# A change to a kernel

A Trainium2 kernel in Tile. Each change is traced through the code before it is run; then its result is given, and at the end why.

## The inputs

From the reference program:

~~~python
D_MODEL = 1024
BATCH = 1
SEQ = 512
DEPTH = 1
ROPE_THETA = 500000.0
POS_OFFSET_MAX = 4096
MLA_HEADS = 8
MLA_NOPE = 64
MLA_ROPE = 32
MLA_V = 64
Q_LORA = 256
KV_LORA = 128
ATTN_QBLOCK = 128
MOBA_HEADS = 8
MOBA_HD = 64
MOBA_ROT = MOBA_HD // 4
MOBA_BLOCK = 256
MOBA_TOPK = 3
MOBA_QCHUNK = 128
MIX_WIDTH = MLA_HEADS * MLA_V + MOBA_HEADS * MOBA_HD
IN_COLS = Q_LORA + KV_LORA + MLA_ROPE + 3 * MOBA_HEADS * MOBA_HD
N_EXPERTS = 32
MOE_TOPK = 4
D_FF = 1024
SWIGLU_LIMIT = 7.0
SWIGLU_ALPHA = 1.702
MOE_BLOCK = 128
DN_ALPHA = (2.0 * DEPTH) ** 0.25
DN_BETA = (8.0 * DEPTH) ** -0.25
kernel_name = 'hymba_mla_moba_gptoss_deepnorm'
~~~

The reference program's inputs, by name, type and shape:

~~~text
x: float32 [1, 512, 1024]
positions: int32 [1, 512]
w_in: float32 [1, 1024, 1952]
q_a_norm: float32 [1, 256]
w_q_b: float32 [1, 256, 768]
kv_a_norm: float32 [1, 128]
w_kv_b: float32 [1, 128, 1024]
w_o: float32 [1, 1024, 1024]
ln1_g: float32 [1, 1024]
ln1_b: float32 [1, 1024]
w_router: float32 [1, 1024, 32]
b_router: float32 [1, 32]
w_gate: float32 [1, 32, 1024, 1024]
b_gate: float32 [1, 32, 1024]
w_up: float32 [1, 32, 1024, 1024]
b_up: float32 [1, 32, 1024]
w_down: float32 [1, 32, 1024, 1024]
b_down: float32 [1, 32, 1024]
ln2_g: float32 [1, 1024]
ln2_b: float32 [1, 1024]
~~~

## The kernel

This version passes the check below. Parts that the changes do not touch are left out, as marked.

~~~python
import math
from contextlib import ExitStack
import numpy as np
import concourse.bass as bass
import concourse.tile as tile
from concourse import mybir
from concourse._compat import with_exitstack
F32 = mybir.dt.float32
F32R = mybir.dt.float32r
BF16 = mybir.dt.bfloat16
I32 = mybir.dt.int32
AF = mybir.ActivationFunctionType
ALU = mybir.AluOpType
AX = mybir.AxisListType
PSUM = bass.MemoryType.PSUM
DRAM = bass.MemoryType.DRAM
P = 128
T = 512
NT = T // P
D = 1024
KD = D // P
E = 32
FF = 1024
DN_ALPHA = 2.0 ** 0.25
NLARGE = 16
NFIX = 1
NEG = -1.0e30
NBMAX = 64
RANK_OF_STEP = [0, 1]
# ... lines 30 to 32 left out
LARGE = [r < NLARGE for r in RANK_OF_STEP]
# ... lines 34 to 43 left out
    put("iota", np.tile(np.arange(T)[None, :], (P, 1)))
# ... lines 45 to 55 left out
    put("keyrow", np.tile(key[None, :], (P, 1)))
# ... lines 57 to 64 left out
    put("seqrow", np.tile(seq[None, :], (P, 1)))
    put("iodup", np.tile(np.concatenate([np.arange(64)] * 2 + [np.arange(64, 96)] * 4)[None, :], (P, 1)))
    put("j64", np.tile((64.0 * np.arange(8))[None, :], (P, 1)))
# ... lines 68 to 74 left out
    return np.ascontiguousarray(a.astype(ml_dtypes.bfloat16))
CONSTB = _const_bf16()
@with_exitstack
def kernel_body(ctx: ExitStack, tc: tile.TileContext, a: dict, out: bass.AP, dbg=None):
    nc = tc.nc
# ... lines 80 to 111 stand in the diff
        return cst[:, o:o + n]
    post = cp.tile([P, NT], I32, name="post")
# ... lines 114 to 122 stand in the diff
        if c1 == 4:
            nc.sync.dma_start(posb_i, a["positions"].partition_broadcast(P))
            nc.sync.dma_start(post, a["pos_tok"])
            nc.sync.dma_start(cst, a["consts"])
    nc.sync.dma_start(wQ, a["wB"][0])
# ... lines 128 to 132 left out
    ident = C("ident")
    V.memset(epst[:, 0:1], 1e-6)
    V.memset(epst[:, 1:2], 1e-5)
    pp = ctx.enter_context(tc.tile_pool(name="pp", bufs=8, space=PSUM))
    def bank(name):
        return pp.tile([P, 512], F32, tag="b", name=name)
# ... lines 139 to 148 left out
    def proj_k(ps, k, h, l, n, ts_=range(NT)):
# ... lines 150 to 160 left out
        for dst, sh, off in ((sn, 0.0, 0.0), (cn, 0.25, math.pi / 2)):
# ... lines 162 to 177 left out
    def trig():
        V.tensor_copy(posf, post)
        V.tensor_tensor(ang, posf.unsqueeze(2).to_broadcast([P, NT, 24]),
                        C("invrow").unsqueeze(1).to_broadcast([P, NT, 24]), ALU.mult)
# ... lines 182 to 189 stand in the diff
    tq = trig()
    for k in range(KD):
        S.copy(xh[:, k, :], xT[:, k, :])
        V.tensor_tensor(xl[:, k, :], xT[:, k, :], xh[:, k, :].bitcast(F32), ALU.subtract)
        h, l = wsplit(wA[:, k, :], 416, f"A{k}")
# ... lines 195 to 199 left out
    class Proj:
# ... lines 201 to 216 left out
        def gen(self):
            for ci in range(3):
                ps = [bank(f"pj{ci}{t}") for t in range(NT)]
                for k in range(KD):
# ... lines 221 to 230 left out
                    if self.pend and k >= 2:
                        self.pend.pop(0)()
                    if k < KD - 1:
                        yield
# ... lines 235 to 242 stand in the diff
                S.copy(vmo[:, t, :], ps)
                return
            tok = pB.tile([P, 512], F32, tag="tok", name=f"tok{ci}_{t}", bufs=4)
            S.activation(tok, ps, AF.Copy, scale=0.125 if ci == 0 else 1.0)
            tv = tok.rearrange("p (h d) -> p h d", h=8)
            u = pB.tile([P, 8, 2, 8], F32, tag="ropu", name=f"ru{ci}_{t}")
# ... lines 249 to 274 left out
    for _ in tq:
        pass
    for dst in sins:
# ... lines 278 to 315 left out
    for h in range(8):
        if h % 2 == 0:
            ps = bank(f"pkn{h}")
            PE.matmul(ps, wkvb[:, h * 64:h * 64 + P], latT[:, 2, :], start=True, stop=True)
            V.tensor_copy(kmT[0:64, h, :], ps[0:64])
            S.copy(kmT[0:64, h + 1, :], ps[64:128])
        ps = bank(f"pqm{h}")
# ... lines 323 to 329 stand in the diff
        pj.adv(1)
    while pj.left > 2 * KD * 2:
        pj.adv(1)
    pj.adv(1)
    for t in range(NT):
        ps = bank(f"pvm{t}")
# ... lines 336 to 340 left out
    class Unit:
# ... lines 342 to 348 left out
        def scores(self):
            pr, i, n, pool, tg = self.pr, self.i, self.n, self.pool, self.tg
# ... lines 351 to 418 left out
    def mix_step():
# ... lines 420 to 423 left out
        if k == 0:
            mixps[t] = [bank(f"mx{t}{h}") for h in range(2)]
        ps = mixps[t]
        ts_ = slice(t * P, (t + 1) * P)
        last = t == NT - 1
        if last and k >= 4:
            mix_pos[0] = KD * NT
# ... lines 431 to 437 stand in the diff
                mix_done.add(t)
        return True
    def mix_to(n):
        while mix_pos[0] < n and mix_step():
            pass
# ... lines 443 to 453 left out
    accp = ctx.enter_context(tc.tile_pool(name="accp", bufs=1))
    acc = accp.tile([P, NT, D], F32, name="acc")
    RT = accp.tile([P, NT, 5, E], BF16, name="RT")
    PG = accp.tile([P, NT, 2 * E], F32, name="PG")
    TTr = accp.tile([P, T], F32R, name="TT")
    TT = TTr.bitcast(F32)
    psel = accp.tile([96, E], BF16, name="psel")
    ordi = accp.tile([1, E], I32, name="ordi")
    nbi = accp.tile([1, 1], I32, name="nbi")
    cnt = accp.tile([P, E + 1], F32, name="cnt")
    rank = accp.tile([P, 1], F32, name="rank")
    capc = accp.tile([P, 1], F32, name="capc")
    nbc = accp.tile([P, 1], F32, name="nbc")
    b3 = accp.tile([96, 2, FF], BF16, name="b3")
    br = accp.tile([P, E], F32, name="br")
    maskd = accp.tile([P, NT, 4, E], BF16, name="maskd")
    pg = accp.tile([P, NT, 4, E], F32, name="pg")
# ... lines 471 to 490 stand in the diff
        bs = bst[i]
        S.copy(b3[:, i], bs)
        V.tensor_tensor(bs[32:64], bs[32:64], b3[32:64, i], ALU.subtract)
        V.tensor_tensor(bs[64:96], bs[64:96], b3[64:96, i], ALU.subtract)
        yield
        S.copy(b3[32:64, i], bs[32:64])
        S.copy(b3[64:96, i], bs[64:96])
        yield
# ... lines 499 to 521 stand in the diff
            yield
        z = acc[:, t, :]
        x1 = p2.tile([P, D], F32, tag="x1", name=f"x1_{t}")
        yield from layer_norm(z, x1, lng, t, p2)
        nc.sync.dma_start(x1d[t * P:(t + 1) * P, :], x1)
        if "x1" in dbg:
            nc.sync.dma_start(dbg["x1"][t * P:(t + 1) * P, :], x1)
        x1T = p2.tile([P, KD, P], F32, tag="x1T", name=f"x1T{t}")
# ... lines 530 to 544 left out
        S.activation(z, x1, AF.Copy, scale=DN_ALPHA)
# ... lines 546 to 556 left out
        tsn = p2.tile([P, 2], F32, tag="ts", name=f"ts{t}")
        ts, nv0 = tsn[:, 0:1], tsn[:, 1:2]
# ... lines 559 to 567 left out
        V.tensor_reduce(maskd[:, t, 0, :], eq.rearrange("p k e -> p e k"), AX.X, ALU.max)
        V.tensor_copy(maskd[:, t, 1:4, :], maskd[:, t, 0:1, :].to_broadcast([P, 3, E]))
        yield
        ppx = bank(f"ppx{t}")
        PE.matmul(ppx[:, 0:E], ustrb, maskd[:, t, 0, :], start=True, stop=(t == 0))
        for t2 in range(t):
# ... lines 574 to 579 stand in the diff
        V.tensor_reduce(pg[:, t, 0, :], eq.rearrange("p k e -> p e k"), AX.X, ALU.add)
        V.tensor_copy(pg[:, t, 1:3, :], pg[:, t, 0:1, :].to_broadcast([P, 2, E]))
        yield
# ... lines 583 to 664 stand in the diff
    def ps_gu(name):
        return bank(name)
    def ps_tr(name):
        return bank(name).rearrange("p (a b) -> p a b", a=4)
    def ps_cb(name):
        return [bank(f"{name}c{c}") for c in range(2)]
    bd3 = p3.tile([96, D], F32R, name="bd3")
    Y = [p3.tile([P, 2, 512], F32R, name=f"Y{i}") for i in range(2)]
# ... lines 673 to 715 stand in the diff
        xv = xg.rearrange("n (p k) -> n k p", k=KD)
        for h in range(2):
            pt = ps_tr(f"pxg{n}{h}")
            for j in range(4):
                PE.transpose(pt[:, j, 0:Cn], xv[0:Cn, 4 * h + j, :], ident[0:Cn, 0:Cn])
            S.copy(xgT[:, 4 * h:4 * h + 4, 0:Cn], pt[:, :, 0:Cn])
        return xgT
    def mat64(ps, xt, w, sel, brow, rot=0, ks=range(KD)):
# ... lines 724 to 739 stand in the diff
                PE.matmul(o[32 * c:32 * c + 32, :], sel.to_broadcast([96, 32]), brow[:, c * 256:(c + 1) * 256],
                          start=False, stop=True)
    def matd32(ps, ht, wd, lam):
# ... lines 743 to 749 stand in the diff
        sg = p3.tile([P, 512], F32, tag="sg", name=f"sg{n}")[:, 0:N]
        V.tensor_scalar(g, pgt, 7.0, None, ALU.min)
        S.activation(sg, g, AF.Sigmoid, scale=1.702)
        return g, sg
    def swi_g2(g, sg):
        V.tensor_tensor(g, g, sg, ALU.mult)
    def swi_u(n, g, pup, N):
        u = p3.tile([P, 512], F32, tag="sg", name=f"u{n}") if N == 512 else \
            p3.tile([P, N], F32, tag=f"u{N}", name=f"u{n}")
        V.tensor_scalar(u, pup, 7.0, -7.0, ALU.min, ALU.max)
        V.scalar_tensor_tensor(u, u, 1.0, g, ALU.add, ALU.mult)
        return u
    class Combine:
        def __init__(self, pair, grp, t, first):
            self.pair, self.grp, self.t, self.first = pair, grp, t, first
        def prep(self):
            ts_ = slice(self.t * P, (self.t + 1) * P)
            self.ohp = p3.tile([P, 2, P], F32R, tag="ohp", name=f"ohp{self.pair}_{self.t}")
            for c in range(2):
                V.tensor_scalar(self.ohp[:, c, :], iota[:, ts_], ip[:, c:c + 1], None, ALU.is_equal)
            if self.grp is not None:
                self.ohz = p3.tile([P, 4, P], F32R, tag="ohz", name=f"ohz{self.pair}_{self.t}")
                for q in range(4):
                    V.tensor_scalar(self.ohz[:, q, :], iota[:, ts_], iz[:, q:q + 1], None, ALU.is_equal)
        def mm(self):
            ts_ = slice(self.t * P, (self.t + 1) * P)
            self.cb = cb = ps_cb(f"cb{self.pair}_{self.t}")
            if self.first:
                for c in range(2):
                    PE.matmul(cb[c], TTr[0:96, ts_], bd3[:, c * 512:(c + 1) * 512], start=True, stop=False)
            for c in range(2):
                for pi in range(2):
                    PE.matmul(cb[c], self.ohp[:, c, :], Y[pi][:, c, :],
                              start=(not self.first and pi == 0), stop=(self.grp is None and pi == 1))
            if self.grp is not None:
                for q in range(4):
                    for pi in range(2):
                        PE.matmul(cb[q // 2][:, (q % 2) * 256:(q % 2 + 1) * 256], self.ohz[:, q, :],
                                  Z[pi][:, q, :], start=False, stop=(pi == 1 and q % 2 == 1))
        def add(self):
            for c in range(2):
                av = acc[:, self.t, c * 512:(c + 1) * 512]
                V.tensor_tensor(av, av, self.cb[c], ALU.add)
    def combine_single(n, t):
        cb = ps_cb(f"cs{n}_{t}")
# ... lines 795 to 816 stand in the diff
        for j in range(4):
            PE.transpose(pt[:, j, :], h[:, j * P:(j + 1) * P], ident)
        S.copy(hT.rearrange("p (c j) n -> p c j n", c=2), pt.rearrange("p j (c n) -> p c j n", c=2))
        return hT
    nop2 = lambda: None
    def step_small(n, par, xt, sel, wg, wu, wd, ix, gt, cbs, pre=nop2, mid=nop2):
        if cbs:
            cbs[0].prep()
        pre()
        pg_ = ps_gu(f"pg{n}")
        mat64(pg_, xt, wg, sel, b3[:, 0, :])
        g, sg = swi_g1(n, pg_, 512)
        mid()
        if cbs:
            cbs[0].mm()
            cbs[1].prep()
            cbs[0].add()
            cbs[1].mm()
        swi_g2(g, sg)
        if cbs:
            cbs[2].prep()
            cbs[1].add()
        pu_ = ps_gu(f"pu{n}")
        mat64(pu_, xt, wu, sel, b3[:, 1, :])
        h = swi_u(n, g, pu_, 512)
        if cbs:
            cbs[2].mm()
            cbs[3].prep()
        hT = transpose_h(n, h)
        if cbs:
            cbs[2].add()
            cbs[3].mm()
# ... lines 849 to 862 stand in the diff
        pu_ = ps_gu(f"pu{n}")
        mat64(pu_, xt, wu, sel, b3[:, 1, :])
        swi_g2(gz, sgz)
        h = swi_u(n, g, pu_, 512)
        puz = ps_gu(f"puz{n}")
# ... lines 868 to 873 stand in the diff
        hT3 = p3.tile([P, KD, 32], F32, tag="hT3", name=f"hT3{n}")
        pt = ps_tr(f"pht3{n}")
        for j in range(2):
            PE.transpose(pt[:, j, :], h32[:, j * P:(j + 1) * P], ident)
# ... lines 878 to 884 stand in the diff
            r = slice(32 * c, 32 * c + 32)
            q = (c - lam) % 4
            S.activation(Z[0][r, q, :], pd2[r, 0:256], AF.Copy, scale=gt[r, 1:2])
# ... lines 888 to 896 stand in the diff
        cum = ob[:, 1280:1281]
        cue = ob[:, 1281:1282]
        nb_ = ob[0:32, 1284:1285]
        us = ob[0:32, 1408:1536].rearrange("p (a e) -> p a e", a=4)
        on = ob[0:32, 1700:1700 + P]
# ... lines 902 to 905 left out
        px = ps_tr("ovc").rearrange("p a b -> p (a b)")
# ... lines 907 to 916 left out
        ps = ps_tr("ovs").rearrange("p a b -> p (a b)")
# ... lines 918 to 920 left out
        V.tensor_scalar(t2, ind, C("eid"), None, ALU.mult)
# ... lines 922 to 936 left out
        with tc.For_i(0, nv, 1) as i:
            row = p3.tile([P, 10], F32, name="ovrow")
            nc.sync.dma_start(row, tbd[bass.ds(i, 1)].rearrange("o p f -> p (o f)"))
            ei = p3.tile([1, 1], I32, name="ovei")
# ... lines 941 to 947 stand in the diff
            gr_ = p3.tile([P, NT], F32, name="ovgr")
            V.tensor_copy(rt[:, :, 0], RT[:, :, 0, 0])
            V.tensor_copy(rt[:, :, 1], RT[:, :, 1, 0])
            V.tensor_copy(rt[:, :, 2], row[:, 4:8])
            V.tensor_tensor(gr_, row[:, 4:8], rt[:, :, 2], ALU.subtract)
            V.tensor_copy(rt[:, :, 3], gr_)
            V.tensor_tensor(gr_, gr_, rt[:, :, 3], ALU.subtract)
# ... lines 955 to 968 stand in the diff
        return route(s, oh, lambda t: RT[:, t, :, s], LARGE[s])
    lam_of, nl = {}, 0
    for s in range(E):
# ... lines 972 to 1032 stand in the diff
    x2 = np.asarray(x)[0]
    wi = np.asarray(w_in)[0].reshape(KD, P, 1952).transpose(1, 0, 2)
    wq = np.asarray(w_q_b)[0].reshape(2, P, 8, 96).transpose(1, 0, 2, 3)
    rope = wq[..., 64:]
    wqb = np.concatenate([wq[..., :64], rope, rope[..., 16:], rope[..., :16]], -1).reshape(P, 2, 1024)
    wkv = np.asarray(w_kv_b)[0].reshape(P, 8, 128)
    wkvb = np.concatenate([wkv[..., :64].reshape(P, 512), wkv[..., 64:].reshape(P, 512)], -1)
# ... lines 1040 to 1075 left out
~~~

## The check

Each version is built for the chip and then run in the instruction-level simulator with its race detector on. The run must end, and the outputs must be finite and agree with the reference within bounds. A version can fail by a data race, a semaphore race, a deadlock, NaN or inf, wrong values, a read of memory that it has not written, or a refusal by the build. The simulator fills memory that was never written with NaN and refuses most reads of bytes that still belong to an earlier tile. Tile gives a tile its slot at its first write; tiles of one tag take their slots in the order in which the code first writes them, while other ready work may be reordered; a deadlock over slots is found when the kernel is built.

## Change 1, to the kernel above

~~~diff
--- before.py
+++ after.py
@@ -80,32 +80,25 @@
     dbg = dbg or {}
     V, S, G, PE = nc.vector, nc.scalar, nc.gpsimd, nc.tensor
     cp = ctx.enter_context(tc.tile_pool(name="cp", bufs=1))
-    ring = ctx.enter_context(tc.tile_pool(name="ring", bufs=4))
+    ring = ctx.enter_context(tc.tile_pool(name="ring", bufs=8))
     dr = ctx.enter_context(tc.tile_pool(name="dr", bufs=1, space=DRAM))
     def rtile(name, dt=F32):
-        return ring.tile([P, 8192], dt, tag="ring", name=name)
+        return ring.tile([P, 4096], dt, tag="ring", name=name)
     NW = CONST.shape[1]
     x1d = dr.tile([T, D], F32, name="x1d")
-    rx = rtile("rx", F32R)
-    rm = rtile("rm")
-    rw1 = rtile("rw1")
-    rw0 = rtile("rw0")
-    xh = rx[:, 0:4096].rearrange("p (k t) -> p k t", k=KD)
-    xl = rx[:, 4096:8192].rearrange("p (k t) -> p k t", k=KD)
-    xT = rm[:, 0:4096].rearrange("p (k t) -> p k t", k=KD)
-    wA = rw0[:, 0:3328].rearrange("p (k c) -> p k c", k=KD)
-    wQ = rw0[:, 3328:7424].rearrange("p (k c) -> p k c", k=KD)
-    wK = rw1[:, 0:4096].rearrange("p (k c) -> p k c", k=KD)
-    wV = rw1[:, 4096:8192].rearrange("p (k c) -> p k c", k=KD)
-    wqb = rw1[:, 4096:6144].rearrange("p (k c) -> p k c", k=2)
-    wkvb = rw1[:, 6144:7168]
-    qmT = rm[:, 0:4096].rearrange("p (h t) -> p h t", h=8)
-    kmT = rm[:, 4096:8192].rearrange("p (h t) -> p h t", h=8)
-    vml = rw0[:, 5376:7424].rearrange("p (j t) -> p j t", j=4)
-    wo = rw1.rearrange("p (k c) -> p k c", k=KD)
-    pb0 = rw0[:, 2048:3072].rearrange("p (s c) -> p s c", s=2)
-    PTb = [rw0[:, 1024 * i:1024 * i + 1024].rearrange("p (s c) -> p s c", s=2) for i in range(2)]
-    attnT = rw0[:, 3328:7424].rearrange("p (k t) -> p k t", k=KD)
+    hxh, hxl = rtile("hxh", F32R), rtile("hxl", F32R)
+    hq, hk, hwk, hwv, hat, hpt = (rtile(n) for n in ("hq", "hk", "hwk", "hwv", "hat", "hpt"))
+    def k8(ap):
+        return ap.rearrange("p (k t) -> p k t", k=KD)
+    xh, xl, xT, wQ, wK, wV, attnT, qmT, kmT = (k8(t_) for t_ in (hxh, hxl, hq, hat, hwk, hwv, hat, hq, hk))
+    wA = hpt[:, 0:3328].rearrange("p (k c) -> p k c", k=KD)
+    wqb = hwv[:, 0:2048].rearrange("p (k c) -> p k c", k=2)
+    wkvb = hwv[:, 2048:3072]
+    vml = hat[:, 2048:4096].rearrange("p (j t) -> p j t", j=4)
+    wo = [t_.rearrange("p (k c) -> p k c", k=4) for t_ in (hwk, hwv)]
+    PTb = [hpt[:, 1024 * i:1024 * i + 1024].rearrange("p (s c) -> p s c", s=2) for i in range(2)]
+    pb0 = hpt[:, 2048:3072].rearrange("p (s c) -> p s c", s=2)
+    oh0 = hpt[:, 3072:3584].bitcast(BF16).rearrange("p (t c) -> p t c", t=NT)
     cst = cp.tile([P, NW], F32, name="cst")
     def C(name):
         o, n = _C[name]
@@ -114,9 +107,11 @@
     gT = cp.tile([P, 3], F32, name="gT")
     cstb = cp.tile([P, 4, P], BF16, name="cstb")
     identb, cmaskb, ustrb, onesb = (cstb[:, i, :] for i in range(4))
-    epst = cp.tile([P, 2], F32, name="epst")
+    epst = cp.tile([P, 3], F32, name="epst")
+    dumm = epst[:, 2:3]
+    tokc = cp.tile([P, NT, 2], BF16, name="tokc")
     ms = ctx.enter_context(tc.manual_schedule())
-    posb_i = rm[:, 4096:4608].bitcast(I32)
+    posb_i = hk[:, 0:512].bitcast(I32)
     for c0, c1 in ((0, 1), (1, 2), (2, 4), (4, 6), (6, 8)):
         nc.sync.dma_start(xT[:, c0:c1], a["xT"][:, c0:c1])
         nc.sync.dma_start(wA[:, c0:c1], a["wA"][:, c0:c1])
@@ -182,8 +177,8 @@
         yield from sincos(ang, nb0, cs[:, 1], cs[:, 0])
         V.tensor_scalar(angT, posb_i, C("invT"), None, ALU.mult)
         yield from sincos(angT, nbT, sinT, cosT)
-    angT = rm[:, 4608:5120]
-    nbT = rm[:, 5120:5632]
+    angT = hk[:, 512:1024]
+    nbT = hk[:, 1024:1536]
     sinT = pB.tile([P, T], F32, name="sinT")
     cosT = pB.tile([P, T], F32, name="cosT")
     pjA = [bank(f"pjA{t}") for t in range(NT)]
@@ -235,8 +230,7 @@
                 for t in range(NT):
                     self.evac(ci, t, ps[t])
                 if ci:
-                    ks = slice(4 * ci - 4, 4 * ci)
-                    nc.sync.dma_start(wo[:, ks, :], a["w_o"].rearrange("p (k c) -> p k c", k=KD)[:, ks, :])
+                    nc.sync.dma_start(wo[ci - 1], a["w_o"][:, 4096 * (ci - 1):4096 * ci])
                 yield
         def evac(self, ci, t, ps):
             if ci == 2:
@@ -323,7 +317,7 @@
         for k in range(2):
             PE.matmul(ps, wqv[:, k, h, :], latT[:, k, :], start=(k == 0), stop=(k == 1))
         S.copy(qmT[0:64, h, :], ps[0:64])
-        qrt = rw0[:, 512 * (h % 4):512 * (h % 4) + 512]
+        qrt = hpt[:, 512 * (h % 4):512 * (h % 4) + 512]
         V.tensor_tensor(qmT[64:96, h, :], ps[64:96], cosT[64:96], ALU.mult)
         V.tensor_tensor(qrt[64:96], ps[96:128], sinT[96:128], ALU.mult)
         G.tensor_tensor(qmT[64:96, h, :], qmT[64:96, h, :], qrt[64:96], ALU.add)
@@ -431,7 +425,7 @@
         for h in range(2):
             hs = slice(512 * h, 512 * h + 512)
             for kk in range(4, KD) if last and k >= 4 else (k,):
-                PE.matmul(ps[h], attnT[:, kk, ts_], wo[:, kk, hs], start=(kk == 0), stop=(kk == KD - 1))
+                PE.matmul(ps[h], attnT[:, kk, ts_], wo[kk // 4][:, kk % 4, hs], start=(kk == 0), stop=(kk == KD - 1))
             if k == KD - 1 or (last and k >= 4):
                 z = acc[:, t, :]
                 V.scalar_tensor_tensor(z[:, hs], z[:, hs], DN_ALPHA, ps[h], ALU.mult, ALU.add)
@@ -471,20 +465,28 @@
     p2 = tc.alloc_tile_pool(name="p2", bufs=1)
     lng = p2.tile([P, 2, D], F32, name="lng")
     wr = p2.tile([P, KD, E], F32, name="wr")
-    bst = [p2.tile([96, D], F32, tag=tg, name=f"bst{i}") for i, tg in enumerate(("x1T", "x1"))]
+    bst = [acc[0:96, 2 + i, :] for i in range(2)]
     for i, nm_ in enumerate(("b_gate", "b_up")):
         for r in range(3):
             nc.sync.dma_start(bst[i][32 * r:32 * r + 32, :], a[nm_])
-    for t in range(NT):
+    def load_acc(t):
         nc.sync.dma_start(acc[:, t, :], a["x"][t * P:(t + 1) * P, :])
+    load_acc(0)
     nc.sync.dma_start(lng[:, 0, :], a["ln1_g"].partition_broadcast(P))
     nc.sync.dma_start(lng[:, 1, :], a["ln1_b"].partition_broadcast(P))
     nc.sync.dma_start(wr, a["w_router"])
     nc.sync.dma_start(br, a["b_router"].partition_broadcast(P))
-    def wload(src, e, name):
-        w = rtile(name)
-        nc.sync.dma_start(w, src[e].rearrange("o (p k) f -> p (o k f)", p=P))
-        return w.rearrange("p (k f) -> p k f", k=KD)
+    load_acc(1)
+    def wload(src, e, name, nchunk=1):
+        sv = src[e].rearrange("o (p k) f -> p (o k f)", p=P)
+        ts = []
+        for h in range(2):
+            w = rtile(f"{name}{h}")
+            n = 4096 // nchunk
+            for c in range(nchunk):
+                nc.sync.dma_start(w[:, n * c:n * c + n], sv[:, 4096 * h + n * c:4096 * h + n * c + n])
+            ts.append(w.rearrange("p (k f) -> p k f", k=4))
+        return ts
     e0 = bass.ds(0, 1)
     early = [wload(a["w_gate"], e0, "wg0"), wload(a["w_up"], e0, "wu0")]
     def bias_prep(i):
@@ -499,23 +501,24 @@
         V.tensor_tensor(bs[64:96], bs[64:96], b3[64:96, i], ALU.subtract)
         S.copy(b3[64:96, i], bs[64:96])
         yield
-    def layer_norm(z, dst, gb, t, pool, eng=None):
+    def layer_norm(z, dst, gb, t, pool):
         st = pool.tile([P, 2, 6], F32, tag="lnst", name=f"lnst{t}", bufs=2)
         mv = pool.tile([P, 2], F32, tag="lnmv", name=f"lnmv{t}", bufs=2)
-        nb = pool.tile([P, 2], F32, tag="lnnb", name=f"lnnb{t}", bufs=2)
+        nb = pool.tile([P, 1], F32, tag="lnnb", name=f"lnnb{t}", bufs=2)
         for h in range(2):
             V.bn_stats(st[:, h, :], z[:, h * 512:(h + 1) * 512])
         V.bn_aggr(mv, st)
-        S.activation(nb[:, 0:1], mv[:, 1:2], AF.Sqrt, scale=1.0, bias=epst[:, 1:2])
-        V.reciprocal(nb[:, 0:1], nb[:, 0:1])
-        V.tensor_scalar(nb[:, 1:2], mv[:, 0:1], nb[:, 0:1], -1.0, ALU.mult, ALU.mult)
+        S.activation(nb, mv[:, 1:2], AF.Sqrt, scale=1.0, bias=epst[:, 1:2])
+        for h in range(2):
+            hs = slice(512 * h, 512 * h + 512)
+            V.scalar_tensor_tensor(dst[:, hs], z[:, hs], mv[:, 0:1], gb[:, 0, hs], ALU.subtract, ALU.mult)
+            if h == 0:
+                V.reciprocal(nb, nb)
         yield
         for h in range(2):
             hs = slice(512 * h, 512 * h + 512)
-            S.activation(dst[:, hs], z[:, hs], AF.Identity, scale=nb[:, 0:1], bias=nb[:, 1:2])
-            V.tensor_tensor(dst[:, hs], dst[:, hs], gb[:, 0, hs], ALU.mult)
-            (eng or V).tensor_tensor(dst[:, hs], dst[:, hs], gb[:, 1, hs], ALU.add)
-            yield
+            V.scalar_tensor_tensor(dst[:, hs], dst[:, hs], nb, gb[:, 1, hs], ALU.mult, ALU.add)
+        yield
     iota = C("iota")
     def gen_ln(t):
         while t not in mix_done:
@@ -574,6 +577,7 @@
             PE.matmul(ppx[:, 0:E], onesb, maskd[:, t2, 0, :], start=False, stop=(t2 == t - 1))
         V.scalar_tensor_tensor(pg[:, t, 3, :], ppx[:, 0:E], 1.0, maskd[:, t, 0, :], ALU.add, ALU.mult)
         V.tensor_scalar(pg[:, t, 3, :], pg[:, t, 3, :], -1.0, None, ALU.add)
+        V.tensor_scalar(oh0[:, t, :], C("iodup"), pg[:, t, 3, 0:1], None, ALU.is_equal)
         V.reciprocal(ts, ts)
         V.tensor_scalar(tv, tv, ts, None, ALU.mult)
         V.tensor_tensor(eq, eq, tv.unsqueeze(2).to_broadcast([P, 4, E]), ALU.mult)
@@ -583,82 +587,39 @@
     def chain(*gs):
         for g in gs:
             yield from g
-    lnq = chain(bias_prep(0), bias_prep(1), gen_ln(0), gen_ln(1), gen_ln(2), gen_ln(3))
+    lnq = chain(gen_ln(0), gen_ln(1), gen_ln(2), gen_ln(3))
+    bq = chain(bias_prep(0), bias_prep(1))
     def cfill(u, w):
         if u is None:
+            next(lnq, None)
+            next(lnq, None)
             return
         q = 2 * (u.pr - 4) + w
         mix_to(8 * u.i - 5 + q + 1)
-        if u.i > 1 or q >= 2:
+        if u.i == 1:
+            if q >= 2:
+                next(bq, None)
+            if q == 7:
+                for _ in bq:
+                    pass
+                load_acc(2)
+                load_acc(3)
+        next(lnq, None)
+        if u.i == 3 and q >= 4:
             next(lnq, None)
     run_units([Unit(pr, i, p2) for i in range(1, NT) for pr in range(4, 8)], cfill, True)
+    S.activation(dumm, epst[:, 0:1], AF.Sqrt)
     if "attnT" in dbg:
         nc.sync.dma_start(dbg["attnT"], attnT)
     mix_to(KD * NT)
     early.append(wload(a["w_down"], e0, "wd0"))
+    tk = C("tokid")
+    G.tensor_copy(tokc[:, :, 0], tk[:, 0:NT])
+    G.tensor_copy(tokc[:, :, 1], tk[:, NT:])
+    G.tensor_copy(RT[:, :, 0, :], tk[:, 0:NT].unsqueeze(2).to_broadcast([P, NT, E]))
+    G.tensor_copy(RT[:, :, 1, :], tk[:, NT:].unsqueeze(2).to_broadcast([P, NT, E]))
     for _ in lnq:
         pass
-    scr = p2.tile([P, D], F32, tag="x1T", name="scr")
-    scr_off = [0]
-    def sct(n, rows=P):
-        o = scr_off[0]
-        scr_off[0] += n
-        return scr[0:rows, o:o + n]
-    pc = bank("pc")
-    for t in range(NT):
-        PE.matmul(pc[:, 0:E], onesb, maskd[:, t, 0, :], start=(t == 0), stop=(t == NT - 1))
-    for t in range(NT):
-        PE.matmul(pc[:, E:E + 1], maskd[:, t].rearrange("p a e -> p (a e)"), onesb[:, 0:1],
-                  start=(t == 0), stop=(t == NT - 1))
-    V.tensor_copy(cnt, pc[:, 0:E + 1])
-    krow = sct(E)
-    kcol = sct(1)
-    V.scalar_tensor_tensor(krow, cnt[:, 0:E], 32.0, C("keyrow"), ALU.mult, ALU.add)
-    V.scalar_tensor_tensor(kcol, cnt[:, E:E + 1], 32.0, C("keycol"), ALU.mult, ALU.add)
-    ptt = bank("ptt")
-    for t in range(NT):
-        PE.transpose(ptt[:, t * P:(t + 1) * P], pg[:, t].rearrange("p a e -> p (a e)"), ident)
-    S.copy(TTr, ptt)
-    V.tensor_tensor(TTr[64:96], ptt[64:96], TT[64:96], ALU.subtract)
-    gtj = sct(E)
-    V.tensor_scalar(gtj, krow, kcol, None, ALU.is_gt)
-    V.tensor_reduce(rank, gtj, AX.X, ALU.add)
-    pbk = sct(2 * E)
-    pcol = sct(E, E)
-    V.tensor_scalar(pbk, C("seqblk"), rank, None, ALU.is_equal)
-    V.tensor_scalar(pcol, C("seqrow")[0:E], rank[0:E], None, ALU.is_equal)
-    V.tensor_scalar(psel, C("seqrow")[0:96], rank[0:96], None, ALU.is_equal)
-    ppg = bank("ppg").rearrange("p (t c) -> p t c", t=NT)[:, :, 0:2 * E]
-    for t in range(NT):
-        PE.matmul(ppg[:, t, :], TT[:, t * P:(t + 1) * P], pbk, start=True, stop=True)
-    po = bank("po")
-    PE.matmul(po[0:1, 0:E], C("eid")[0:E, :], pcol, start=True, stop=True)
-    tk = C("tokid")
-    G.tensor_copy(RT[:, :, 0, :], tk[:, 0:NT].unsqueeze(2).to_broadcast([P, NT, E]))
-    G.tensor_copy(RT[:, :, 1, :], tk[:, NT:].unsqueeze(2).to_broadcast([P, NT, E]))
-    V.tensor_copy(PG, ppg)
-    gs = PG[:, :, E:2 * E]
-    gr = sct(NT * E).rearrange("p (t e) -> p t e", e=E)
-    V.tensor_copy(RT[:, :, 2, :], gs)
-    V.tensor_tensor(gr, gs, RT[:, :, 2, :], ALU.subtract)
-    V.tensor_copy(RT[:, :, 3, :], gr)
-    V.tensor_tensor(gr, gr, RT[:, :, 3, :], ALU.subtract)
-    V.tensor_copy(RT[:, :, 4, :], gr)
-    late = []
-    def late_prep():
-        V.tensor_scalar(capc, rank, float(NLARGE), 32.0, ALU.is_lt, ALU.mult)
-        V.tensor_scalar(capc, capc, 64.0, None, ALU.add)
-        ov = sct(1)
-        V.tensor_tensor(ov, cnt[:, E:E + 1], capc, ALU.subtract)
-        nbj = sct(8)
-        V.tensor_scalar(nbj, C("j64"), ov, None, ALU.is_lt)
-        V.tensor_reduce(nbc, nbj, AX.X, ALU.add)
-        nbb = sct(1, E).bitcast(BF16)[:, 0:1]
-        V.tensor_copy(nbb, nbc[0:E])
-        pn = bank("pn")
-        PE.matmul(pn[0:1, 0:1], nbb, onesb[0:E, 0:1], start=True, stop=True)
-        V.tensor_copy(nbi, pn[0:1, 0:1])
-    late_prep()
     p2.release()
     pE.release()
     p3 = ctx.enter_context(tc.tile_pool(name="p3", bufs=1))
@@ -673,43 +634,56 @@
     Z = [p3.tile([P, 4, 256], F32R, name=f"Z{i}") for i in range(2)]
     ip = p3.tile([P, 2], F32, name="ip")
     iz = p3.tile([P, 4], F32, name="iz")
-    def bdown_prep():
+    Yo = [z_.rearrange("p a b -> p (a b)").rearrange("p (a b) -> p a b", a=2) for z_ in Z]
+    ipo = iz[:, 0:2]
+    def bdown_load():
+        bds = []
         for h, tag in enumerate(("g512", "sg")):
+            b = p3.tile([P, 512], F32, tag=tag, name=f"bds{h}")[0:96]
+            for r in range(3):
+                nc.sync.dma_start(b[32 * r:32 * r + 32], a["b_down"][:, 512 * h:512 * h + 512])
+            bds.append(b)
+        return bds
+    def bdown_prep(bds):
+        for h in range(2):
             hs = slice(512 * h, 512 * h + 512)
-            bds = p3.tile([P, 512], F32, tag=tag, name=f"bds{h}")[0:96]
-            for r in range(3):
-                nc.sync.dma_start(bds[32 * r:32 * r + 32], a["b_down"][:, hs])
-            S.copy(bd3[:, hs], bds)
-            V.tensor_tensor(bd3[32:64, hs], bds[32:64], bd3[32:64, hs].bitcast(F32), ALU.subtract)
+            S.copy(bd3[:, hs], bds[h])
+            V.tensor_tensor(bd3[32:64, hs], bds[h][32:64], bd3[32:64, hs].bitcast(F32), ALU.subtract)
     def route_oh(n, posc, large):
         No = 256 if large else 128
         oh = p3.tile([P, NT, 256], BF16, tag="oh", name=f"oh{n}")
         V.tensor_tensor(oh[:, :, 0:No], C("iodup")[:, 0:No].unsqueeze(1).to_broadcast([P, NT, No]),
                         posc.to_broadcast([P, NT, No]), ALU.is_equal)
         return oh
-    def route(n, oh, rhs_t, large):
-        Cn = 96 if large else 64
-        px = ps_tr(f"px{n}").rearrange("p a b -> p (a b)")
-        for t in range(NT):
-            PE.matmul(px[:, 0:5], oh[:, t, 0:128], rhs_t(t), start=(t == 0), stop=(t == NT - 1))
-        if large:
-            for t in range(NT):
-                PE.matmul(px[:, 8:13], oh[:, t, 128:256], rhs_t(t), start=(t == 0), stop=(t == NT - 1))
-        nx = 2 if large else 1
+    def route_tiles(n):
         xs = p3.tile([P, 2, 8], F32, tag="xs", name=f"xs{n}", bufs=3)
         ix = p3.tile([P, 2], F32, tag="ix", name=f"ix{n}", bufs=4)
         gt = p3.tile([P, 2], F32, tag="gt", name=f"gt{n}", bufs=4)
         ii = p3.tile([96, 1], I32, tag="ii", name=f"ii{n}", bufs=3)
-        V.tensor_copy(xs[:, 0:nx, 0:5], px[:, 0:16].rearrange("p (a b) -> p a b", a=2)[:, 0:nx, 0:5])
-        V.tensor_tensor(ix[:, 0:nx], xs[:, 0:nx, 0], xs[:, 0:nx, 1], ALU.add)
-        V.tensor_reduce(gt[:, 0:nx], xs[:, 0:nx, 2:5], AX.X, ALU.add)
+        return xs, ix, gt, ii
+    def route_mm(px, oh, rhs_t, large, n):
+        for c in range(2 if large else 1):
+            for t in range(NT):
+                PE.matmul(px[:, 8 * c:8 * c + n], oh[:, t, 128 * c:128 * c + 128], rhs_t(t),
+                          start=(t == 0), stop=(t == NT - 1))
+    def gather(n, ii, ix, large):
+        Cn = 96 if large else 64
         V.tensor_copy(ii[0:64], ix[0:64, 0:1])
         if large:
             V.tensor_copy(ii[64:96], ix[64:96, 1:2])
         xg = p3.tile([96, D], F32, tag="xg", name=f"xg{n}")
         G.indirect_dma_start(out=xg[0:Cn], out_offset=None, in_=x1d,
                              in_offset=bass.IndirectOffsetOnAxis(ap=ii[0:Cn], axis=0))
-        return xg, ix, gt
+        return xg
+    def route(n, oh, rhs_t, large):
+        px = ps_tr(f"px{n}").rearrange("p a b -> p (a b)")
+        route_mm(px, oh, rhs_t, large, 5)
+        nx = 2 if large else 1
+        xs, ix, gt, ii = route_tiles(n)
+        V.tensor_copy(xs[:, 0:nx, 0:5], px[:, 0:16].rearrange("p (a b) -> p a b", a=2)[:, 0:nx, 0:5])
+        V.tensor_tensor(ix[:, 0:nx], xs[:, 0:nx, 0], xs[:, 0:nx, 1], ALU.add)
+        V.tensor_reduce(gt[:, 0:nx], xs[:, 0:nx, 2:5], AX.X, ALU.add)
+        return gather(n, ii, ix, large), ix, gt
     def load_x(n, xg, large):
         Cn = 96 if large else 64
         xgT = p3.tile([P, KD, 96], F32, tag="xgT", name=f"xgT{n}", bufs=2)
@@ -724,16 +698,16 @@
         for k in ks:
             for c in range(2):
                 hf = c ^ rot
-                PE.matmul(ps[64 * c:64 * c + 64, :], xt[:, k, 0:64], w[:, k, hf * 512:(hf + 1) * 512],
+                PE.matmul(ps[64 * c:64 * c + 64, :], xt[:, k, 0:64], w[k // 4][:, k % 4, hf * 512:(hf + 1) * 512],
                           start=(k == 0), stop=(k == KD - 1 and brow is None))
-        if brow is not None:
+        if brow is not None and ks[-1] == KD - 1:
             for c in range(2):
                 PE.matmul(ps[64 * c:64 * c + 64, :], sel.to_broadcast([96, 64]), brow[:, c * 512:(c + 1) * 512],
                           start=False, stop=True)
     def mat32(o, xt, w, sel, brow, ks=range(KD)):
         for k in ks:
             for c in range(4):
-                PE.matmul(o[32 * c:32 * c + 32, :], xt[:, k, 64:96], w[:, k, c * 256:(c + 1) * 256],
+                PE.matmul(o[32 * c:32 * c + 32, :], xt[:, k, 64:96], w[k // 4][:, k % 4, c * 256:(c + 1) * 256],
                           start=(k == 0), stop=False)
         if ks[-1] == KD - 1:
             for c in range(4):
@@ -743,7 +717,7 @@
         for k in range(KD):
             for c in range(4):
                 q = (c - lam) % 4
-                PE.matmul(ps[32 * c:32 * c + 32, 0:256], ht[:, k, :], wd[:, k, q * 256:(q + 1) * 256],
+                PE.matmul(ps[32 * c:32 * c + 32, 0:256], ht[:, k, :], wd[k // 4][:, k % 4, q * 256:(q + 1) * 256],
                           start=(k == 0), stop=(k == KD - 1))
     def swi_g1(n, pgt, N):
         g = p3.tile([P, N], F32, tag=f"g{N}", name=f"g{n}")
@@ -795,22 +769,22 @@
         ts_ = slice(t * P, (t + 1) * P)
         ohp = p3.tile([P, 2, P], F32R, tag="ohp", name=f"ohs{n}_{t}", bufs=1)
         for c in range(2):
-            V.tensor_scalar(ohp[:, c, :], iota[:, ts_], ip[:, c:c + 1], None, ALU.is_equal)
+            V.tensor_scalar(ohp[:, c, :], iota[:, ts_], ipo[:, c:c + 1], None, ALU.is_equal)
         for c in range(2):
             r = slice(64 * c, 64 * c + 64)
             for pi in range(2):
-                PE.matmul(cb[c], ohp[r, c, :], Y[pi][r, c, :], start=(pi == 0), stop=(pi == 1))
+                PE.matmul(cb[c], ohp[r, c, :], Yo[pi][r, c, :], start=(pi == 0), stop=(pi == 1))
         for c in range(2):
             av = acc[:, t, c * 512:(c + 1) * 512]
             V.tensor_tensor(av, av, cb[c], ALU.add)
-    def emit_y(pd, ix, gt, par):
+    def emit_y(pd, ix, gt, par, Yt, ipt):
         for c in range(2):
             r = slice(64 * c, 64 * c + 64)
             hf = c ^ par
-            S.activation(Y[0][r, hf, :], pd[r], AF.Copy, scale=gt[r, 0:1])
-            V.scalar_tensor_tensor(Y[1][r, hf, :], pd[r], gt[r, 0:1], Y[0][r, hf, :].bitcast(F32),
+            S.activation(Yt[0][r, hf, :], pd[r], AF.Copy, scale=gt[r, 0:1])
+            V.scalar_tensor_tensor(Yt[1][r, hf, :], pd[r], gt[r, 0:1], Yt[0][r, hf, :].bitcast(F32),
                                    ALU.mult, ALU.subtract)
-            V.tensor_copy(ip[r, hf:hf + 1], ix[r, 0:1])
+            V.tensor_copy(ipt[r, hf:hf + 1], ix[r, 0:1])
     def transpose_h(n, h):
         hT = p3.tile([P, KD, 64], F32, tag="hT", name=f"hT{n}")
         pt = ps_tr(f"pht{n}")
@@ -849,14 +823,16 @@
             cbs[3].add()
         pd = ps_gu(f"pd{n}")
         mat64(pd, hT, wd, None, None, par)
-        emit_y(pd, ix, gt, par)
-    def step_large(n, par, lam, xt, sel, wg, wu, wd, ix, gt, pre, mid):
+        emit_y(pd, ix, gt, par, Y, ip)
+    def step_large(n, par, lam, xt, sel, wg, wu, wd, ix, gt, pre, mid, mid2):
         pre()
         pg_ = ps_gu(f"pg{n}")
-        mat64(pg_, xt, wg, sel, b3[:, 0, :])
+        pgz = ps_gu(f"pgz{n}")
+        mat64(pg_, xt, wg, sel, b3[:, 0, :], ks=range(0, 4))
+        mat32(pgz[:, 0:256], xt, wg, sel, b3[:, 0, :], range(0, 4))
+        mat64(pg_, xt, wg, sel, b3[:, 0, :], ks=range(4, KD))
         g, sg = swi_g1(n, pg_, 512)
-        pgz = ps_gu(f"pgz{n}")
-        mat32(pgz[:, 0:256], xt, wg, sel, b3[:, 0, :])
+        mat32(pgz[:, 0:256], xt, wg, sel, b3[:, 0, :], range(4, KD))
         swi_g2(g, sg)
         mid()
         gz, sgz = swi_g1(f"z{n}", pgz[:, 0:256], 256)
@@ -868,6 +844,7 @@
         mat32(puz[:, 0:256], xt, wu, sel, b3[:, 1, :], range(0, 4))
         hT = transpose_h(n, h)
         mat32(puz[:, 0:256], xt, wu, sel, b3[:, 1, :], range(4, KD))
+        mid2()
         h32 = swi_u(f"z{n}", gz, puz[:, 0:256], 256)
         pd = ps_gu(f"pd{n}")
         mat64(pd, hT, wd, None, None, par, range(0, 5))
@@ -878,7 +855,7 @@
         S.copy(hT3.rearrange("p (q j) n -> p q j n", j=2),
                pt[:, 0:2, :].rearrange("p j (q n) -> p q j n", n=32))
         mat64(pd, hT, wd, None, None, par, range(5, KD))
-        emit_y(pd, ix, gt, par)
+        emit_y(pd, ix, gt, par, Y, ip)
         pd2 = ps_gu(f"pd2{n}")
         matd32(pd2, hT3, wd, lam)
         for c in range(4):
@@ -888,9 +865,15 @@
             V.scalar_tensor_tensor(Z[1][r, q, :], pd2[r, 0:256], gt[r, 1:2], Z[0][r, q, :].bitcast(F32),
                                    ALU.mult, ALU.subtract)
             V.tensor_copy(iz[r, q:q + 1], ix[r, 1:2])
+    def ov_mat(ps, xt, src, es, sel, brow):
+        sv = src[es].rearrange("o (p k) f -> p (o k f)", p=P)
+        w = [outb.rearrange("p (k f) -> p k f", k=4)] * 2
+        for h in range(2):
+            nc.sync.dma_start(outb, sv[:, 4096 * h:4096 * h + 4096])
+            mat64(ps, xt, w, sel, brow, ks=range(4 * h, 4 * h + 4))
     def overflow(nv):
         tbd = dr.tile([NBMAX, P, 10], F32, name="tbd")
-        ob = rtile("ovf")
+        ob = tailbuf[:, 2048:4096]
         tb = ob[:, 0:NBMAX * 10].rearrange("p (b f) -> p b f", f=10)
         ind = ob[:, 1024:1024 + NBMAX]
         t2 = ob[:, 1152:1152 + NBMAX]
@@ -941,7 +924,6 @@
             V.tensor_copy(ei, row[0:1, 9:10])
             e = nc.sync.value_load(ei, min_val=0, max_val=E - 1)
             es = bass.ds(e, 1)
-            wg, wu, wd = wload(a["w_gate"], es, "owg"), wload(a["w_up"], es, "owu"), wload(a["w_down"], es, "owd")
             sel = p3.tile([96, 1], BF16, name="ovsel")
             V.tensor_copy(sel, row[0:96, 8:9])
             rt = p3.tile([P, NT, 5], BF16, name="ovrt")
@@ -955,14 +937,23 @@
             V.tensor_copy(rt[:, :, 4], gr_)
             xg, ix, gt = route(100, route_oh(100, row[:, 0:NT].unsqueeze(2), False), lambda t: rt[:, t, :], False)
             xt = load_x(100, xg, False)
-            step_small(100, 0, xt, sel, wg, wu, wd, ix, gt, [])
+            pg_ = ps_gu("ovpg")
+            ov_mat(pg_, xt, a["w_gate"], es, sel, b3[:, 0, :])
+            g, sg = swi_g1(100, pg_, 512)
+            swi_g2(g, sg)
+            pu_ = ps_gu("ovpu")
+            ov_mat(pu_, xt, a["w_up"], es, sel, b3[:, 1, :])
+            hT = transpose_h(100, swi_u(100, g, pu_, 512))
+            pd = ps_gu("ovpd")
+            ov_mat(pd, hT, a["w_down"], es, None, None)
+            emit_y(pd, ix, gt, 0, Yo, ipo)
             for t in range(NT):
                 combine_single(100, t)
     def lstep(s):
         e = nc.sync.value_load(ordi[0:1, s:s + 1], min_val=0, max_val=E - 1)
         es = bass.ds(e, 1)
         return (wload(a["w_gate"], es, f"wg{s}"), wload(a["w_up"], es, f"wu{s}"),
-                wload(a["w_down"], es, f"wd{s}"))
+                wload(a["w_down"], es, f"wd{s}", 2 if s == E - 1 else 1))
     def roh(s):
         return route_oh(s, PG[:, :, s:s + 1], LARGE[s])
     def rstep(s, oh):
@@ -972,61 +963,173 @@
         if LARGE[s]:
             lam_of[s] = nl
             nl += 1
-    routed = {0: rstep(0, roh(0))}
-    routed[1] = rstep(1, roh(1))
+    px0 = bank("px0")
+    route_mm(px0, oh0, lambda t: tokc[:, t, :], True, 2)
+    xs0, ix0, gt0, ii0 = route_tiles(0)
+    V.tensor_reduce(ix0, px0[:, 0:16].rearrange("p (a b) -> p a b", a=2)[:, :, 0:2], AX.X, ALU.add)
+    xg0 = gather(0, ii0, ix0, True)
+    bds = bdown_load()
+    scr = p3.tile([P, 256], F32, tag="u256", name="scr")
+    scr_off = [0]
+    def sct(n, rows=P):
+        o = scr_off[0]
+        scr_off[0] += n
+        return scr[0:rows, o:o + n]
+    pc = bank("pc")
+    for t in range(NT):
+        PE.matmul(pc[:, 0:E], onesb, maskd[:, t, 0, :], start=(t == 0), stop=(t == NT - 1))
+    for t in range(NT):
+        PE.matmul(pc[:, E:E + 1], maskd[:, t].rearrange("p a e -> p (a e)"), onesb[:, 0:1],
+                  start=(t == 0), stop=(t == NT - 1))
+    ptt = bank("ptt")
+    for t in range(NT):
+        PE.transpose(ptt[:, t * P:(t + 1) * P], pg[:, t].rearrange("p a e -> p (a e)"), ident)
+    V.tensor_copy(cnt, pc[:, 0:E + 1])
+    krow = sct(E)
+    kcol = sct(1)
+    V.scalar_tensor_tensor(krow, cnt[:, 0:E], 32.0, C("keyrow"), ALU.mult, ALU.add)
+    V.scalar_tensor_tensor(kcol, cnt[:, E:E + 1], 32.0, C("keycol"), ALU.mult, ALU.add)
+    S.copy(TTr, ptt)
+    gtj = sct(E)
+    V.tensor_scalar(gtj, krow, kcol, None, ALU.is_gt)
+    V.tensor_reduce(rank, gtj, AX.X, ALU.add)
+    pbk = sct(2 * E)
+    pcol = sct(E, E)
+    V.tensor_scalar(pcol, C("seqrow")[0:E], rank[0:E], None, ALU.is_equal)
+    po = bank("po")
+    PE.matmul(po[0:1, 0:E], C("eid")[0:E, :], pcol, start=True, stop=True)
+    V.tensor_scalar(psel, C("seqrow")[0:96], rank[0:96], None, ALU.is_equal)
+    V.tensor_scalar(pbk, C("seqblk"), rank, None, ALU.is_equal)
     V.tensor_copy(ordi, po[0:1, 0:E])
-    bdown_prep()
-    xts = {0: load_x(0, routed[0][0], LARGE[0])}
+    V.tensor_tensor(TTr[64:96], ptt[64:96], TT[64:96], ALU.subtract)
+    xts = {0: load_x(0, xg0, True)}
+    ppg = bank("ppg").rearrange("p (t c) -> p t c", t=NT)[:, :, 0:2 * E]
+    for t in range(NT):
+        PE.matmul(ppg[:, t, :], TT[:, t * P:(t + 1) * P], pbk, start=True, stop=True)
+    V.tensor_copy(PG, ppg)
+    gs = PG[:, :, E:2 * E]
+    gr = p3.tile([P, NT, E], F32, tag="g256", name="gr")
+    V.tensor_copy(RT[:, :, 2, :], gs)
+    V.tensor_tensor(gr, gs, RT[:, :, 2, :], ALU.subtract)
+    V.tensor_copy(RT[:, :, 3, :], gr)
+    V.tensor_tensor(gr, gr, RT[:, :, 3, :], ALU.subtract)
+    V.tensor_copy(RT[:, :, 4, :], gr)
+    bdown_prep(bds)
+    oh1 = roh(1)
+    def late_prep():
+        pxg = bank("pxg0")
+        route_mm(pxg, oh0, lambda t: RT[:, t, 2:5, 0], True, 3)
+        V.tensor_reduce(gt0, pxg[:, 0:16].rearrange("p (a b) -> p a b", a=2)[:, :, 0:3], AX.X, ALU.add)
+        V.tensor_scalar(capc, rank, float(NLARGE), 32.0, ALU.is_lt, ALU.mult)
+        V.tensor_scalar(capc, capc, 64.0, None, ALU.add)
+        ov = sct(1)
+        V.tensor_tensor(ov, cnt[:, E:E + 1], capc, ALU.subtract)
+        nbj = sct(8)
+        V.tensor_scalar(nbj, C("j64"), ov, None, ALU.is_lt)
+        V.tensor_reduce(nbc, nbj, AX.X, ALU.add)
+        nbb = sct(1, E).bitcast(BF16)[:, 0:1]
+        V.tensor_copy(nbb, nbc[0:E])
+        pn = bank("pn")
+        PE.matmul(pn[0:1, 0:1], nbb, onesb[0:E, 0:1], start=True, stop=True)
+        V.tensor_copy(nbi, pn[0:1, 0:1])
+    routed = {0: (xg0, ix0, gt0)}
     weights = {0: early}
     queue = []
     grp_ready = []
+    ohs = {}
+    def tail_setup():
+        nc.sync.dma_start(gb2[:, 0, :], a["ln2_g"].partition_broadcast(P))
+        nc.sync.dma_start(gb2[:, 1, :], a["ln2_b"].partition_broadcast(P))
     for s in range(E):
         if s + 1 < E:
             weights[s + 1] = lstep(s + 1)
+        if s == E - 1:
+            tailbuf, outb = rtile("tailbuf"), rtile("outb")
+            gb2 = tailbuf[:, 0:2048].rearrange("p (a d) -> p a d", a=2)
+            tail_setup()
+            nv = nc.values_load(nbi[0:1, 0:1], min_val=0, max_val=NBMAX)
+            with tc.If(nv > 0):
+                overflow(nv)
         wg, wu, wd = weights.pop(s)
         xg, ix, gt = routed.pop(s)
-        ohs = {}
-        def pre(s=s):
-            if s + 2 < E:
-                ohs[0] = roh(s + 2)
-        def mid(s=s):
+        def ld(s=s):
             if s + 1 < E:
                 xts[s + 1] = load_x(s + 1, routed[s + 1][0], LARGE[s + 1])
             if s + 2 < E:
-                routed[s + 2] = rstep(s + 2, ohs[0])
+                routed[s + 2] = rstep(s + 2, ohs.pop(s + 2))
+        def oh_(s=s):
+            if s + 2 < E:
+                ohs[s + 2] = roh(s + 2)
         lam = lam_of.get(s)
         args = (xts.pop(s), psel[:, s:s + 1], wg, wu, wd, ix, gt)
-        if lam is None:
-            step_small(s, s % 2, *args, queue, pre, mid)
+        if s == 0:
+            def mid0():
+                routed[1] = rstep(1, oh1)
+                oh_()
+                late_prep()
+            step_large(s, 0, 0, *args, nop2, mid0, ld)
+        elif lam is None:
+            step_small(s, s % 2, *args, queue, oh_, ld)
             queue = []
         else:
             assert not queue
-            step_large(s, s % 2, lam % 4, *args, pre, mid)
-            if lam % 4 == 3 or lam == NLARGE - 1:
-                grp_ready.append(lam // 4)
+            step_large(s, s % 2, lam % 4, *args, oh_, ld, nop2)
+        if lam is not None and (lam % 4 == 3 or lam == NLARGE - 1):
+            grp_ready.append(lam // 4)
         if s % 2 == 1:
             g_ = grp_ready.pop(0) if grp_ready else None
             queue = [Combine(s // 2, g_, t, s == 1) for t in range(NT)]
         if "step" in dbg and s + 1 == dbg["step"]:
             break
-    for q_ in queue:
-        q_.prep()
-        q_.mm()
-        q_.add()
-    nv = nc.values_load(nbi[0:1, 0:1], min_val=0, max_val=NBMAX)
-    with tc.If(nv > 0):
-        overflow(nv)
-    gb2 = rtile("gb2")[:, 0:2 * D].rearrange("p (a d) -> p a d", a=2)
-    nc.sync.dma_start(gb2[:, 0, :], a["ln2_g"].partition_broadcast(P))
-    nc.sync.dma_start(gb2[:, 1, :], a["ln2_b"].partition_broadcast(P))
-    ob_ = rtile("ob")[:, 0:NT * D].rearrange("p (t d) -> p t d", t=NT)
+    assert all(q_.grp is None for q_ in queue)
+    pz = {}
+    def acc_to_psum(t):
+        pz[t] = ps_cb(f"cbz{t}")
+        for c in range(2):
+            PE.matmul(pz[t][c], ident, acc[:, t, c * 512:(c + 1) * 512], start=True, stop=False)
+    def finish(t):
+        q_ = queue[t]
+        for c in range(2):
+            for pi in range(2):
+                PE.matmul(pz[t][c], q_.ohp[:, c, :], Y[pi][:, c, :], start=False, stop=(pi == 1))
+    def ln2(t):
+        z = pz[t]
+        st = p3.tile([P, 2, 6], F32, tag="lnst", name=f"lnst2{t}", bufs=2)
+        mv = p3.tile([P, 2], F32, tag="lnmv", name=f"lnmv2{t}", bufs=2)
+        nb = p3.tile([P, 2], F32, tag="lnnb", name=f"lnnb2{t}", bufs=2)
+        o = outb[:, t * D:(t + 1) * D]
+        for h in range(2):
+            V.bn_stats(st[:, h, :], z[h])
+        V.bn_aggr(mv, st)
+        S.activation(nb[:, 0:1], mv[:, 1:2], AF.Sqrt, scale=1.0, bias=epst[:, 1:2])
+        V.reciprocal(nb[:, 0:1], nb[:, 0:1])
+        V.tensor_scalar(nb[:, 1:2], mv[:, 0:1], nb[:, 0:1], -1.0, ALU.mult, ALU.mult)
+        return z, nb, o
+    def ln2_apply(t, z, nb, o):
+        for h in range(2):
+            hs = slice(512 * h, 512 * h + 512)
+            S.activation(o[:, hs], z[h], AF.Identity, scale=nb[:, 0:1], bias=nb[:, 1:2])
+            G.tensor_tensor(o[:, hs], o[:, hs], gb2[:, 0, hs], ALU.mult)
+            V.tensor_tensor(o[:, hs], o[:, hs], gb2[:, 1, hs], ALU.add)
+            nc.sync.dma_start(out[t * P:(t + 1) * P, hs], o[:, hs])
+    if "step" in dbg:
+        return
+    S.activation(dumm, epst[:, 0:1], AF.Sqrt)
+    queue[0].prep()
+    acc_to_psum(0)
+    acc_to_psum(1)
+    prev = None
     for t in range(NT):
-        o = ob_[:, t, :]
-        if "acc" in dbg:
-            nc.sync.dma_start(dbg["acc"][:, t, :], acc[:, t, :])
-        for _ in layer_norm(acc[:, t, :], o, gb2, 10 + t, p3, None):
-            pass
-        nc.sync.dma_start(out[t * P:(t + 1) * P, :], o)
+        finish(t)
+        if t + 2 < NT:
+            acc_to_psum(t + 2)
+        if t + 1 < NT:
+            queue[t + 1].prep()
+        cur = (t,) + ln2(t)
+        if prev is not None:
+            ln2_apply(*prev)
+        prev = cur
+    ln2_apply(*prev)
 def host_arrays(x, positions, w_in, q_a_norm, w_q_b, kv_a_norm, w_kv_b, w_o, ln1_g, ln1_b,
                 w_router, b_router, w_gate, b_gate, w_up, b_up, w_down, b_down, ln2_g, ln2_b):
     f = np.ascontiguousarray
~~~

### Trace

1. Hunks in order.
- Ring: 4 slots of 8192 fp32 become 8 of 4096. Views become halves; `oh0` is new in `hpt[:, 3072:3584]`.
- `epst` gains a column, `tokc` is new, and `posb_i/angT/nbT` move to `hk`.
- `wo` becomes two tiles, with new load and `mix_step` indices; `qrt` moves to `hpt`.
- `bst` moves into `acc[0:96, 2+i]`, `load_acc` is split, `wload` returns two halves.
- `layer_norm` is refactored, `oh0` is written in `gen_ln`, and `cfill` is repaced.
- Ranking moves after `p2.release()` into p3 tags `u256` and `g256`.
- `route` is split; `mat64/mat32/matd32` index `w[k // 4][:, k % 4]`.
- `step_large` opens `pgz` earlier and gains `mid2`. Overflow moves before step 31 and uses `tailbuf`, `outb`, `Yo`, `ipo`.
- The tail copies acc into PSUM and normalizes from there.

2. Ring layout. The slots hold 8 × 16 KiB = 128 KiB, equal to 4 × 32 KiB. The eight halves fill all slots. Old `kmT` was `rm[:, 4096:8192]` with `posb_i` at its offset 0, and `hk[:, 0:512]` keeps that overlap. `vml` was at offset 2048 of `attnT`, and `hat[:, 2048:4096]` keeps it. `wqb` and `wkvb` keep their offsets inside `wV`. `hpt` holds PTb 0:2048, pb0 2048:3072, oh0 3072:3584. oh0 needs 4 × 256 bf16 = 2048 bytes = 512 words. It overlaps only `wA` (0:3328), which is consumed in the projections. Closed.

3. `wo`. `nc.sync.dma_start(wo[ci - 1], a["w_o"][:, 4096 * (ci - 1):4096 * ci])` writes `hwk` after the ci=1 projection and `hwv` after ci=2. Half 0 holds k 0 to 3, as `wo[kk // 4][:, kk % 4, hs]` reads. The destination is [P,4,1024], the source [P,4096]. Counts and order agree, but whether the builder accepts unequal ranks is not printed. It stays a residual risk, not a finding.

4. Does the sync queue block on early weights? wg0 and wu0 need four halves before the units `for pr in range(4, 8)`. `hxh/hxl` are finished with the projections. attnT slices 4 to 7 overlay `vml`, so pairs 4 to 7 are the other attention, and `hq/hk` (qmT, kmT) have no visible reader there. Four slots are therefore available, and the later `load_acc(2)` and `load_acc(3)` on the same queue are not stuck behind a slot that needs them. The unit bodies are left out, so this rests on the printed overlay.

5. Bias staging in acc. bst[0] is acc slice 2, bst[1] slice 3, rows 0 to 95. At u.i=1, `next(bq, None)` runs for q 2 to 7, and q=7 drains bq before `load_acc(2)`. At that call mix_to gets 8−5+8 = 11, inside t=1, whose row block was loaded by `load_acc(1)`. The t=2 update, at mix position 24, comes at u.i=3, q=4, since 24−5+q+1 = 24. The reload covers all 128 partitions. Closed.

6. `layer_norm`. The first pass gives (z−mean)·g; the reciprocal of `nb` follows the ACT square root; the second gives ·nb+b. Both half-passes of the second come after the reciprocal, so the result is the old formula.

7. Step 0 routing. `V.tensor_scalar(oh0[:, t, :], C("iodup"), pg[:, t, 3, 0:1], ...)` follows both writes of `pg[:, t, 3, :]`. iodup is 128+128 = 256 wide. `tokc` is filled by `G.tensor_copy` before `route_mm(px0, ...)`, which writes columns 0:2 and 8:10. `ix0` reduces exactly `[:, :, 0:2]`. The c=1 start clears the bank's bits only after group c=0 has stopped; the Trainium skill's PSUM page states that bits, not data, are cleared. Closed.

8. p3 scratch. `sct` uses 32+1+32+64+32 = 161, then 1+8+1, total 171 of 256. `scr` shares `u256` with `swi_u("z0")`, called after mid0 and so after `late_prep`. `gr` shares `g256`, and `bds` shares `g512` and `sg`; all are consumed before step 0's `swi_g1`. `xs0` is never written, and `gt0` is first written after `gt1`. With slots given at first write and gt bufs=4, at most three are live. Closed.

9. Step 0 and the ring. wg0, wu0, wd0 take six halves and hpt is held by oh0 until `late_prep`. One slot is free for lstep(1); its next half waits. Could that wait cycle? Step 0 needs no sync DMA issued after lstep(1): bds was loaded earlier, and gathers are issued on G. The weight readers proceed and release slots. `oh1` is consumed by rstep(1) before `oh_()` refills the single-buffer tag. Step 0 makes xts[1], routed[2]; step 1 writes ohs[3] in pre and consumes it in ld. A middle step has the same chain; at s=30 only load_x(31) remains.

10. Split matmuls. pg_ runs k 0 to 3, pgz k 0 to 3, pg_ k 4 to 7 plus bias, pgz k 4 to 7 plus bias. They are separate banks, so interleaved groups do not clear one another. The bias is guarded by `ks[-1] == KD - 1`. `ov_mat` gives halves 0..3 and 4..7, start at k=0, stop at the end.

11. Overflow before step 31. Does it damage live Z, iz or Y? Large steps assert an empty queue, so they cannot directly follow an odd step. With step 0 large, 16 of them fit as 0, 1, 3, ..., 29. The rank table is left out. Group 3 is then combined during step 30, and Z is free at s=31. Y keeps step 30's half because overflow writes `Yo`. `ob` reaches 1700+128 = 1828 of 2048, beside gb2 in 0:2048; lines 902 to 905 are unseen. `outb` is first written inside the If, and later fully by `S.activation(o...)`. If the branch is skipped, no read precedes that write. Slot handling across the If is builder behaviour that the lines do not settle.

12. Ring tail. Step 31 holds six halves; tailbuf and outb take the two others once step 30's weights are read. No further load follows.

13. PSUM tail. acc_to_psum(0) and (1) use 4 banks; at t=0 slice 2 makes 6; at t=1 slice 3 makes 8, before `ln2_apply(0)`. Is a ninth needed? No: t=2 and t=3 allocate none, so eight suffices and nothing waits on itself. fp32 `ident` × acc with start, then F32R products without start, accumulate in one bank. `ohp` for t+1 is written after finish(t). `nb` bufs=2: slot 0 is reused at t=2, after ln2_apply(0).

14. Engine legality. bn_stats reads one PSUM tensor, ACT reads PSUM, and `G.tensor_tensor` touches only outb and gb2 in SBUF, as the Trainium skill's PSUM page requires. The acc sum is complete: pair 14 was added in step 30, overflow before 31, pair 15 in `finish`.

15. No certain fault emerged. The riskiest new access is `outb`, whose slot opens inside a conditional; full overwrite by the ACT pass before G reads closes it. The rank mismatch of the `w_o` load is the other open risk. The forecast is a pass, with some reserve for the build.

Verdict before the run: it passes the check (chance of passing: 69 in 100).

### Result

The version passed the check.

## Why change 1 passed

A near version deadlocked:

~~~text
DeadlockException: Deadlock detected!
Tile ovc_9654 (needed by I-9649, BassTileConditionalBlock from kernel.py::1032) is waiting for a slot of tag 'b' of pool 'pp' (bufs=8); only 1 of that tag's slots is held (by pd31_9618), but this control-flow block can't start until as many are free as its body uses.
If the tiles on a line above must be live at the same time, raise bufs= for their tag or give some of them another tag.
  line 1163, in kernel: with _tile.TileContext(nc) as tc:
~~~

From that version to this one (the hunks that bear on the fault; 3 others are left out):

~~~diff
--- before.py
+++ after.py
@@ -794,5 +794,5 @@
         return hT
     nop2 = lambda: None
-    def step_small(n, Yt, ipt, par, xt, sel, wg, wu, wd, ix, gt, cbs, pre=nop2, mid=nop2, before_y=nop2):
+    def step_small(n, par, xt, sel, wg, wu, wd, ix, gt, cbs, pre=nop2, mid=nop2):
         if cbs:
             cbs[0].prep()
@@ -824,6 +824,5 @@
         pd = ps_gu(f"pd{n}")
         mat64(pd, hT, wd, None, None, par)
-        before_y()
-        emit_y(pd, ix, gt, par, Yt, ipt)
+        emit_y(pd, ix, gt, par, Y, ip)
     def step_large(n, par, lam, xt, sel, wg, wu, wd, ix, gt, pre, mid, mid2):
         pre()
@@ -1028,8 +1041,4 @@
         nc.sync.dma_start(gb2[:, 0, :], a["ln2_g"].partition_broadcast(P))
         nc.sync.dma_start(gb2[:, 1, :], a["ln2_b"].partition_broadcast(P))
-    def before_last_y():
-        nv = nc.values_load(nbi[0:1, 0:1], min_val=0, max_val=NBMAX)
-        with tc.If(nv > 0):
-            overflow(nv)
     for s in range(E):
         if s + 1 < E:
@@ -1039,4 +1048,7 @@
             gb2 = tailbuf[:, 0:2048].rearrange("p (a d) -> p a d", a=2)
             tail_setup()
+            nv = nc.values_load(nbi[0:1, 0:1], min_val=0, max_val=NBMAX)
+            with tc.If(nv > 0):
+                overflow(nv)
         wg, wu, wd = weights.pop(s)
         xg, ix, gt = routed.pop(s)
@@ -1058,5 +1070,5 @@
             step_large(s, 0, 0, *args, nop2, mid0, ld)
         elif lam is None:
-            step_small(s, Y, ip, s % 2, *args, queue, oh_, ld, before_last_y if s == E - 1 else nop2)
+            step_small(s, s % 2, *args, queue, oh_, ld)
             queue = []
         else:
~~~

The place that could most easily break is the conditional `with tc.If(nv > 0):` around `overflow(nv)`. The rule for the banks here comes from the message: of tag `b`, this control-flow block can't start until as many slots are free as its body uses, as the message puts it.

Recounted from the printed code, one overflow pass writes "ovc", "ovs", px100, two pxg100 banks, "ovpg", "ovpu", pht100, "ovpd" and four pairs in `combine_single`. That is 17 tiles over `bufs=8`, so all eight banks are likely needed.

Here the If stands under `if s == E - 1:`, before `weights.pop(s)` and before any bank of step 31 is written. Step 30's banks already have their last readers in earlier code: `emit_y`, `Combine.add`, the copies in `load_x`. All eight can drain.

The near version called `before_y()` between `mat64(pd, hT, wd, None, None, par)` and `emit_y(...)`. Bank pd31 was then written but read only after the block. The message says the same: one slot held by pd31_9618, and ovc_9654 waiting. The block waits for pd31, and its reader stands behind the block. That build gave no program.

The ring is safe likewise: at step 31 six weight halves plus `tailbuf` and `outb` fill eight slots, and `ov_mat` streams through `outb` instead of opening new ones.

On a chip. No chip run of this version is shown, and a pass in the simulator leaves that open.

The trace in hindsight. The forecast was right, but the deciding place was only half examined. Step 11 reached the conditional and left it at "Slot handling across the If is builder behaviour"; it never counted PSUM banks free at the block. Step 12 correctly counts 6 + 2 ring halves. Step 13's 4, 6, 8 banks recount correctly, but concern the tail only.

Steps 4, 5 and 11 lean partly on left-out lines (unit bodies, the mix order, the rank table).

The pass settles for the checker the unequal ranks of the `wo` load in step 3, the slot of `outb` in steps 11 and 15, and the fp32 and F32R products sharing a bank in step 13.

To carry over. When a conditional block that uses a tag's whole set of slots is moved in a Tile kernel, list the tiles of that tag already written before it and read only after it. Where the written order is fixed, as by `tc.manual_schedule()` in this kernel, one such tile is enough to deadlock the build.
